# A change to a kernel

A Trainium2 kernel in raw Bass. Each change is traced through the code before it is run; then its result is given, and at the end why.

## The inputs

From the reference program:

~~~python
D_MODEL = 1024
BATCH = 1
SEQ = 512
DEPTH = 1
GRID_W = 64
CTX_LEN = 256
EPS = 1e-6
N_MOD = 6
SSD_EXPAND = 2
D_SSD = SSD_EXPAND * D_MODEL
SSD_HEADDIM = 64
SSD_HEADS = D_SSD // SSD_HEADDIM
SSD_GROUPS = 4
SSD_HPG = SSD_HEADS // SSD_GROUPS
SSD_STATE = 128
SSD_CONV = 3
SSD_CHUNK = 128
D_BC = SSD_GROUPS * SSD_STATE
D_XBC = D_SSD + 2 * D_BC
DT_MIN = 1e-3
DT_MAX = 1e-1
ATT_HEADS = 16
ATT_KV_HEADS = 4
ATT_GROUP = ATT_HEADS // ATT_KV_HEADS
ATT_HEADDIM = 64
WINDOW = 128
ATT_BLOCK = 128
D_Q = ATT_HEADS * ATT_HEADDIM
D_KV = ATT_KV_HEADS * ATT_HEADDIM
ROPE_BASE = 10000.0
D_FF = 2816
FFN_CONV = 3
N_BRANCH = 2
Z0 = 0
XBC0 = Z0 + D_SSD
DT0 = XBC0 + D_XBC
Q0 = DT0 + 2 * SSD_HEADS
K0 = Q0 + D_Q
V0 = K0 + D_KV
G0 = V0 + D_KV
D_IN = G0 + N_BRANCH * D_MODEL
CHUNK = 64
MEM_LEN = 256
NEG = -1e30
FOX_HEAD_DIM = 64
D_FOX = 3 * D_MODEL // 4
FOX_HEADS = D_FOX // FOX_HEAD_DIM
Q_BLOCK = 128
D_S5 = 3 * D_MODEL // 4
S5_GROUP = 16
S5_GROUPS = D_S5 // S5_GROUP
def setup_inputs(seed=0):
    out = dict(first_inputs(seed))
    for name, value in second_inputs(seed + 1).items():
        if name != "x":
            out[name + "_2"] = value
    return out
def setup_inputs(seed=0):
    import zlib
    import numpy as np
    out = dict(_drawn_inputs(seed))
    spreads = {}
    factors = {'ctx': 3.76,
     'b_mod': 5.101,
     'norm1_g': 4.253,
     'norm2_g': 3.496,
     'ssd_conv_b': 8.0,
     'ssd_d': 51.156,
     'ssd_norm_g': 6.457,
     'att_sink': 8.0,
     'ffn_conv_b': 8.0,
     'g_norm_2': 8.0,
     'g_mem_norm_2': 8.0,
     'g_final_2': 8.349,
     'b_merge_2': 41.701,
     'lam_re_2': 64.0,
     'lam_im_2': 64.0,
     'log_step_2': 62.712,
     's5_b_re_2': 64.0,
     's5_b_im_2': 64.0,
     's5_c_re_2': 64.0,
     's5_c_im_2': 64.0,
     'b_glu_2': 64.0}
    for name, (base, spread) in spreads.items():
        noise = np.random.default_rng([zlib.crc32(name.encode()), seed]).standard_normal(out[name].shape)
        drawn = base * np.exp(spread * noise) if base else spread * noise
        out[name] = __import__('jax').numpy.asarray(drawn.astype(out[name].dtype))
    for name, factor in factors.items():
        out[name] = (out[name] * factor).astype(out[name].dtype)
    return out
~~~

## The kernel

This version passes the check below. Parts that the changes do not touch are left out, as marked.

~~~python
from contextlib import ExitStack
import numpy as np
import concourse.bass as bass
from concourse import mybir
ALU = mybir.AluOpType
ACT = mybir.ActivationFunctionType
F32 = mybir.dt.float32
F32R = mybir.dt.float32r
BF16 = mybir.dt.bfloat16
AXX = mybir.AxisListType.X
P = 128
EPS = 1e-6
L = 512
# ... lines 14 to 36 left out
    def wait_ge(self, points):
        for name, v in points:
            if self.seen.get(name, 0) < v:
                self.seen[name] = v
                self.e.wait_ge(self.sems[name], v)
# ... lines 42 to 44 left out
    def __init__(self, table, sems, sem, name, engine=None, by=1):
        sems[name] = sem
        self.table, self.sem, self.name, self.engine, self.by, self.n = table, sem, name, engine, by, 0
    def mark(self, *events):
        self.n += self.by
        if self.engine is not None:
            self.engine.recent = (self.name, self.n)
        for k in events:
            self.table.points.setdefault(k, []).append((self.name, self.n))
        return self.sem, self.by
# ... lines 55 to 63 left out
        before, self.users[k] = self.users[k], use
# ... lines 65 to 77 left out
    at, done, out = [0] * len(tasks), [0.0] * len(tasks), []
# ... lines 79 to 185 left out
def fox_steps():
# ... lines 187 to 193 left out
    def fq(m):
        return [(SHARE["fq"], [("fq", m)]), (0.0, [("fqout", m)])]
    def gf(m):
        return [(SHARE["gf"], [("gf", m)]), (0.0, [("gfout", m)])]
    def qm(m):
# ... lines 199 to 303 left out
    (('modout', 0), ('mod', 0, 1)),
]
def order():
    o = steps()
# ... lines 308 to 314 stand in the diff
    o = [("init",), ("norm1",), ("bring",)] + a[0] + a[1] + [("total", "in"), ("root", "in")] + a[2] + a[3] + [("modt", 2)]
    o += b[0] + [("modsel", 2), ("modout", 2), ("rms", "in"), ("hv", 0), ("hv", 1)] + b[1] + b[2] + [("hv", 2)] + b[3] + [("modt", 0)]
    o += c[0] + [("modsel", 0), ("modout", 0), ("h1", 0), ("hv", 3)] + c[1] + [("h1", 1)] + c[2] + c[3] + [("modt", 3)]
    o += d[0] + [("modsel", 3), ("modout", 3), ("hv", 4), ("h1", 2)] + d[1] + [("hv", 5), ("h1", 3)] + d[2] + [("hv", 6)] + d[3] + [("modt", 1)]
# ... lines 319 to 338 left out
    for m in range(8):
        o += ahead["os", m] + [("os", m)] + behind["os", m] + {0: mem[0], 2: mem[1], 3: [("root", "mem")], 4: mem[2], 5: mem[3] + mem[4], 6: mem[5] + mem[6]}.get(m, [])
    for m in range(8):
        o += ahead["wout", m] + [("sums", "x1", m - 1)] * (m > 0) + [("wout", m)] + behind["wout", m]
# ... lines 343 to 346 left out
    o += sum(([("sums", "x2", m - 1)] * (m > 0) + [("down", m)] + [("memin",)] * (m == 1) + [("s5num",)] * (m == 3) for m in range(8)), [])
# ... lines 348 to 411 left out
    if g is None or s in DUO:
# ... lines 413 to 418 left out
        self.blocks, self.first, self.upto, self.pair, self.loads = [], {}, [], [], []
# ... lines 420 to 461 left out
        self.low = ["dve" if lo <= p < hi or p in own else "pool" for p in range(len(self.blocks))]
def program(nc, A, out, plan, before):
    ctx = ExitStack()
    with ctx:
        table, sems = Table(), {}
        def signal(name, engine=None, by=1):
            return Signal(table, sems, ctx.enter_context(nc.semaphore(name)), name, engine, by)
        def at(*event):
            return before.points[event] if before else []
# ... lines 471 to 477 left out
        PE, ACTE, DVE, POOL, SP = (Engine(e, sems, n) for e, n in (
            (nc.tensor, "PE"), (nc.scalar, "ACT"), (nc.vector, "DVE"), (nc.gpsimd, "POOL"), (nc.sync, "SP")))
# ... lines 480 to 482 left out
        w_high, x_high, a_moved, a_func, a_step = (signal(n, ACTE) for n in ("w_high", "x_high", "a_moved", "a_func", "a_step"))
        v_wlow, v_xlow, v_moved, v_made, v_step = (signal(n, DVE) for n in ("v_wlow", "v_xlow", "v_moved", "v_made", "v_step"))
        p_wlow, p_xlow, p_made, p_step = (signal(n, POOL) for n in ("p_wlow", "p_xlow", "p_made", "p_step"))
# ... lines 486 to 497 left out
        f_row = [signal(f"f_row{i}", by=16) for i in range(4)]
        swap_in = [signal(f"swap_in{i}", by=16) for i in range(2)]
        u_in = [signal(f"u_in{i}", by=16) for i in range(3)]
        def sbuf(name, shape, kb, dt=F32):
            return nc.alloc_sbuf_tensor_at(name, shape, dt, offset=384 + int(kb * 1024))
# ... lines 503 to 509 left out
        ps = ctx.enter_context(nc.psum_tensor("ps", [P, 8, 512], F32))
# ... lines 511 to 514 left out
        rows = small("rows", [P, 156])
# ... lines 516 to 531 left out
        ident, ones = C("ident"), C("ones")
# ... lines 533 to 586 left out
        hn_h, hn_l = sbuf("hn_h", [P, 8, LC], 178, F32R), sbuf("hn_l", [P, 8, LC], 186, F32R)
        mk0, mk = sbuf("mk0", [P, 4, LC], 194), sbuf("mk", [P, 4, LC], 102)
        mv = sbuf("mv", [P, 2, 512], 106)
        H_h, H_l = sbuf("H_h", [P, 8, L], 58, F32R), sbuf("H_l", [P, 8, L], 74, F32R)
# ... lines 591 to 604 stand in the diff
        apow, arev = sbuf("apow", [P, 2, 24, 9], 164), sbuf("arev", [P, 2, 24, 8], 165.75)
        cc, bbar = sbuf("cc", [P, 2, 24, 16], 167.25), sbuf("bbar", [P, 2, 24, 16], 170.25)
        z8, q8 = sbuf("z8", [P, 2, 24, 8], 173.5), sbuf("q8", [P, 2, 24, 8], 175)
        rot = sbuf("rot", [P, 2, 2, 256], 176.5)
# ... lines 609 to 666 left out
        def bank(use, ring, wide=1):
# ... lines 668 to 684 left out
        def bank_of(use):
            return slot("bank", use)
        def fscores(h, n):
            a = 128 if n == 1 else 0
            return ps[:, bank_of(("fscore", h, 0 if n == 1 else n)), a:a + (n + 1) * 128]
        def heads(x):
# ... lines 691 to 693 left out
        def head_scale(x):
            return x.unsqueeze(2).to_broadcast([P, 8, 64])
# ... lines 696 to 706 left out
            return n, i // 4, lo, hi, nw, 512 - nw * 128, nw * 128 + 257
        sq_ring = Ring(table, "sq", [0, 1])
        sq1_ring = Ring(table, "sq1", [0, 1, 2, 3])
# ... lines 710 to 716 stand in the diff
        NORM = {"in": (sq1, LT, 8, sq1_ring), "mem": (sqm, LC, 8, sqm_ring)}
        for n in ("x1", "x2", "x2f"):
            NORM[n] = (sq4, L, 8, sq4_ring)
        TOTAL = {"x1": ([accn[:, 0, :]], 4), "x2": ([accn[:, 0, :], accn[:, 1, :]], 4), "mem": ([sqm[:, 0, :]], 2)}
        parts_of = lambda n: ["x2", "x2f"] if n == "x2" else [n]
        def fence(engine, name):
            told = {"PE": [turned, ssd_done, sums_done] if name == "ssd" else [], "ACT": [x_high, a_moved, a_func, a_step], "DVE": [v_xlow, v_moved, v_made, v_step], "POOL": [p_xlow, p_made, p_step]}
# ... lines 724 to 727 left out
        def tensor_program():
# ... lines 729 to 736 left out
            def gemm(s):
# ... lines 738 to 740 left out
                for n, k0 in enumerate(range(0, kt, 8)):
# ... lines 742 to 744 left out
                    PE.wait_ge(at("high", p))
# ... lines 746 to 793 left out
            def token_major(s):
# ... lines 795 to 802 left out
                for k in range(8):
                    i = plan.pair[p + k // 4] % PAIRS
                    w = slice((k % 4) * 256, (k % 4 + 1) * 256)
                    if k % 4 == 0:
                        PE.wait_ge(at("high", p + k // 4))
# ... lines 808 to 817 left out
            for s in plan.order:
# ... lines 819 to 842 left out
                elif k == "duo":
                    two, q = s[1:3], s[3]
                    hi, lo = PAIR[gemm_of(two[0])[3]]
                    for x in two:
                        p = plan.first[x]
                        b = bank((x, 0), ring_of_gemms[0]) if q == 0 else bank_of((x, 0))
                        if q == 0:
                            PE.wait_ge(at("high", p))
# ... lines 851 to 1101 left out
                elif k == "score":
                    _, i, j = s
                    n, kv, lo, hi, nw, w0, Wd = window(i)
# ... lines 1105 to 1129 left out
                elif k == "pv":
                    i = s[1]
                    n, kv, lo, hi, nw, w0, Wd = window(i)
# ... lines 1133 to 1162 left out
                elif k == "s5x":
                    m = s[1]
                    b = bank(s, (2,))
                    PE.wait_ge(at("B rows", m, 0) + at("B rows", m, 1))
# ... lines 1167 to 1187 left out
                elif k == "fl":
                    narrow(s, 12, "H", LAT)
                elif k == "fscore":
                    _, h, n = s
                    if h == 0 and n == 0:
# ... lines 1193 to 1205 stand in the diff
                    _, h, kb = s
                    b = bank(s, OLDEST)
                    for n in range(kb, 4):
# ... lines 1209 to 1222 left out
                elif k == "mscore":
                    _, h, n = s
                    b = bank(s, OLDEST)
                    PE.wait_ge(at("qm", h))
# ... lines 1227 to 1250 left out
        def scalar_program():
            e = ACTE.e
            def split_high(upto):
                while high[0] < len(plan.split_at) and plan.split_at[high[0]] < upto:
# ... lines 1255 to 1259 left out
                    elif high[0] >= PAIRS:
                        ACTE.wait_ge(at("used", plan.split_at[high[0] - PAIRS]))
                    o = halves(i)[:, :, 0:64] if p == plan.first["dt", 0] else home(p)[0]
                    x = raww[:, p % RAWS, 0:n]
                    e.copy(o, x.rearrange("p (k c) -> p k c", c=64) if p == plan.first["dt", 0] else x).then_inc(*w_high.mark(("high", p)))
                    high[0] += 1
            high = [0]
# ... lines 1267 to 1276 left out
            def high_part(x, k, src, *made):
                ACTE.wait_ge(list(made))
                dst = PAIR[x][0](k)
                e.copy(as_time(dst) if len(src.shape) == 3 else dst, src).then_inc(*x_high.mark(("high part", x, k)))
# ... lines 1281 to 1294 left out
            for t, s in enumerate(plan.order):
# ... lines 1296 to 1305 left out
                elif k == "modt":
                    j = s[1]
                    ACTE.wait_ge(at("modulation", j))
                    if j not in (2, 4):
                        ACTE.wait_ge(at("modulation turned", {0: 2, 3: 0, 1: 3}.get(j, j - 1)))
                    e.copy((mrow if j < 4 else mrow2)[:, :], ps[:, bank_of(("mod", j)), 0:128]).then_inc(*a_step.mark(("modulation rows", j)))
                elif k == "h1":
# ... lines 1313 to 1316 left out
                    e.activation(hT_h[:, j, 0:L], v[:, 0:L], ACT.Identity, bias=modS[:, j, 0:1]).then_inc(*x_high.mark(("high part", "hT", j)))
                    e.activation(hT_h[:, j, L:LT], v[:, L:LT], ACT.Identity, bias=modS[:, j, 1:2]).then_inc(*x_high.mark(("high part", "hT", j)))
                elif k == "dt":
                    if s[1] == 0:
                        for t0, t1 in ALL:
                            ACTE.wait_ge(at("gemm", s, t0))
                            e.copy(dtT[:, t0:t1], ps[:, bank_of((s, t0)), 0:t1 - t0]).then_inc(
                                *a_moved.mark(("out of", (s, t0)), ("dt rows",)))
                    elif s[1] == 1:
                        ACTE.wait_ge(at("row constants"))
                        e.activation(rows[:, 64:128], rows[:, 64:128], ACT.Exp).then_inc(*a_func.mark(("a",)))
# ... lines 1328 to 1425 left out
                elif k == "tmout":
# ... lines 1427 to 1433 left out
                    e.copy(d[:, c, q * 256:(q + 1) * 256], ps[:, bank_of(("tm",) + s[1:]), 0:256]).then_inc(
                        *a_moved.mark(("out of", ("tm",) + s[1:]), ("token major", name, q, c)))
                elif k == "kout":
                    m = s[1]
                    ACTE.wait_ge(at("group read", 2))
                    for t0, t1 in ALL:
                        ACTE.wait_ge(at("gemm", ("k", m), t0))
                        e.copy(kT[:, m - 8, t0:t1], ps[:, bank_of((("k", m), t0)), 0:t1 - t0]).then_inc(
                            *a_moved.mark(("out of", (("k", m), t0)), ("q raw", m)))
                elif k == "rms":
                    if s[1] == "y":
                        ACTE.wait_ge(at("spread", "rms", "y"))
                        e.mul(rstd[:, :], ps[:, bank_of(("rms", "y")), :], 0.25).then_inc(*a_moved.mark(("rstd y",), ("out of", ("rms", "y"))))
# ... lines 1447 to 1455 left out
                elif k == "qout":
# ... lines 1457 to 1459 left out
                    e.mul(raw[:, i, :], ps[:, bank_of((src, 0)), :], 0.125).then_inc(*a_moved.mark(("out of", (src, 0)), ("q raw", m)))
                elif k == "kst":
# ... lines 1462 to 1464 left out
                    for half in (0, 1):
                        e.copy(kst[kv][0][64 * half:64 * half + 64, :], kT[r, kv // 2, :]).then_inc(*x_high.mark(("k high", kv)))
                elif k == "qrot" and s[1] < 8:
# ... lines 1468 to 1472 left out
                    for half in (0, 1):
                        r = slice(64 * half, 64 * half + 64)
                        e.copy(qst[m // 2 % 2][2 * (m % 2) + half][r, :], raw[r, slot("raw", m), :]).then_inc(*x_high.mark(("q high", m)))
                elif k == "score":
                    _, i, j = s
                    n, kv, lo, hi, nw, w0, Wd = window(i)
# ... lines 1479 to 1483 left out
                elif k == "pt":
                    _, i, kb = s
                    if kb % 2 == 0:
# ... lines 1487 to 1489 left out
                        e.copy(PT[:, kb, :, :].rearrange("p a b -> p (a b)"), ps[:, bank_of(s), :]).then_inc(*a_moved.mark(("PT", i, kb), ("out of", s)))
# ... lines 1491 to 1516 left out
                elif k == "h2":
                    j = s[1]
                    ACTE.wait_ge(at("h2 made", j))
                    e.activation(h2_h[:, j, :], vt2[:, slot("vt2", j), :], ACT.Identity, bias=modS[:, 24 + j, 0:1]).then_inc(*x_high.mark(("high part", "h2", j)))
# ... lines 1521 to 1546 left out
                elif k == "mkout":
                    m, src = s[1], ("mk", s[1])
                    ACTE.wait_ge(at("gemm", src, 0))
                    e.copy(mk0[:, m, :], ps[:, bank_of((src, 0)), 0:LC]).then_inc(*a_moved.mark(("out of", (src, 0)), ("mk", m)))
# ... lines 1551 to 1562 left out
                elif k == "u":
                    m = s[1]
                    ACTE.wait_ge(at("gemm", s, 0))
                    if m >= 2:
                        ACTE.wait_ge(at("u stored", m - 2))
# ... lines 1568 to 1582 stand in the diff
                elif k == "s5g":
                    m = s[1]
                    for q in (0, 1):
                        ACTE.wait_ge(at("B turned", m, q))
                        if m:
                            ACTE.wait_ge(at("driven", m - 1))
                        e.copy(Gx[:, q, :, :].rearrange("p a b -> p (a b)"), ps[:, bank_of((s, q)), :]).then_inc(
                            *a_moved.mark(("out of", (s, q)), ("B rows", m, q)))
# ... lines 1591 to 1601 left out
                elif k == "fscore":
# ... lines 1603 to 1606 left out
                    exp_row(frow(hb, n), fscores(h, n), smf[:, 4 * hb + n, :], ("fexps", h, n),
                            at("frow max", h, 1 if n == 0 else n), *{0: (), 1: (("out of", ("fscore", h, 0)),)}.get(n, (("out of", s),)))
# ... lines 1609 to 1613 left out
                elif k == "fpt":
                    _, h, kb = s
                    if kb % 2 == 0:
# ... lines 1617 to 1621 left out
                        e.copy(fcol(h, kb), ps[:, bank_of(s), kb * 128:L]).then_inc(*a_moved.mark(("fPT", h, kb), ("out of", s)))
                elif k == "fout":
                    j = s[1]
                    ACTE.wait_ge(at("fattended", j))
                    e.copy(yf[:, j, :], ps[:, bank_of(("fpv", j)), :]).then_inc(*a_moved.mark(("out of", ("fpv", j)), ("fox", j)))
# ... lines 1627 to 1632 left out
                elif k == "qmout":
                    m, src = s[1], ("qm", s[1])
                    ACTE.wait_ge(at("gemm", src, 0))
                    e.mul(ym[:, m, :], ps[:, bank_of((src, 0)), :], float(128) ** -0.5).then_inc(*a_moved.mark(("out of", (src, 0)), ("qm", m)))
# ... lines 1637 to 1653 left out
                elif k == "mpt":
# ... lines 1655 to 1658 left out
                    e.copy(PTm[:, kb, :], ps[:, bank_of(s), :]).then_inc(*a_moved.mark(("mPT", h, kb), ("out of", s)))
# ... lines 1660 to 1697 left out
                elif k == "xturn":
                    _, half, c = s
                    ACTE.wait_ge(at("x turned by rows", half, c))
                    if half:
                        ACTE.wait_ge(at("x row kept", 0, c))
                    e.copy(xrow[:, c, :], ps[:, bank_of(s), :]).then_inc(*a_moved.mark(("out of", s), ("x row", half, c)))
# ... lines 1704 to 1723 left out
        def vector_program():
# ... lines 1725 to 1735 left out
            low = [0]
            def after_last():
                DVE.wait_ge(DVE.here())
# ... lines 1739 to 1767 left out
            def rms(n):
                nb = {"in": 6, "mem": 2}.get(n, 4)
                sums = nst[:, 8, :]
                DVE.wait_ge(at("sum", n))
                after_last()
                if n != "y":
                    sums = ps[:, bank_of(("stat", n)), :]
# ... lines 1775 to 1836 left out
            def scores_row(i, j):
                Wd = window(i)[6]
# ... lines 1839 to 1908 left out
            for t, s in enumerate(plan.order):
# ... lines 1910 to 2177 left out
                elif k == "score":
                    _, i, j = s
                    n, kv, lo, hi, nw, w0, Wd = window(i)
# ... lines 2181 to 2336 left out
                elif k == "s5bar":
# ... lines 2338 to 2346 left out
                    e.memset(Hp[:, :, :, :, :], 0.0).then_inc(*v_made.mark(("B bar",)))
# ... lines 2348 to 2369 left out
                elif k == "s5rot":
# ... lines 2371 to 2379 left out
                    e.tensor_tensor(W_(0).rearrange("p (q c) -> p q c", q=2), x.rearrange("p (q c) -> p q c", q=2),
                                    tre.unsqueeze(1).to_broadcast([P, 2, 256]), ALU.mult).then_inc(*v_step.mark())
# ... lines 2382 to 2385 left out
                    e.tensor_tensor(half(W_(2), 1), half(W_(0), 1), half(W_(1), 1), ALU.subtract).then_inc(*v_step.mark(("inputs turned", m)))
# ... lines 2387 to 2391 left out
                elif k == "s5back":
# ... lines 2393 to 2395 left out
                    e.tensor_tensor(W_(0).rearrange("p (q c) -> p q c", q=2), W_(3).rearrange("p (q c) -> p q c", q=2),
                                    tre.unsqueeze(1).to_broadcast([P, 2, 256]), ALU.mult).then_inc(*v_step.mark())
                    e.tensor_tensor(half(W_(1), 0), half(W_(3), 1), tim, ALU.mult).then_inc(*v_step.mark())
                    e.tensor_tensor(half(W_(1), 1), half(W_(3), 0), tim, ALU.mult).then_inc(*v_step.mark(("turns read", m)))
                elif k == "s5hp":
# ... lines 2401 to 2405 left out
                    for q, (name, op) in enumerate((("re", ALU.subtract), ("im", ALU.add))):
# ... lines 2407 to 2425 left out
                elif k == "fl":
                    DVE.wait_ge(at("gemm", s, 0))
                    e.tensor_scalar(ffs[:, 3, :], ps[0:12, bank_of((s, 0)), :], -1.0, V("bfc")[0:12, :], ALU.mult, ALU.subtract).then_inc(
                        *v_moved.mark(("out of", (s, 0)), ("forget logits",)))
                elif k == "forget":
                    fu, fw, fn, fl = (ffs[:, i, :] for i in range(4))
# ... lines 2432 to 2439 stand in the diff
                    if n < 2:
                        if n == 0:
                            for i in (0, 1):
                                row_max(fscores(h, i), smf[:, 4 * hb + i, :], at("fscores", h, 1), ("frow max", h, i))
                    else:
                        row_max(fscores(h, n), smf[:, 4 * hb + n, :], at("fscores", h, n), ("frow max", h, n))
# ... lines 2446 to 2459 left out
                elif k == "gfout":
                    m, src = s[1], ("gf", s[1])
# ... lines 2462 to 2465 left out
                    e.tensor_tensor(yf[:, m, :], x, yf[:, m, :], ALU.mult).then_inc(*v_made.mark(("free", "sq", src)))
# ... lines 2467 to 2486 left out
                elif k == "mpv":
# ... lines 2488 to 2490 left out
                    e.tensor_tensor(ym[:, h, :], ym[:, h, :], ps[:, bank_of(s), :], ALU.mult).then_inc(*v_made.mark(("out of", s)))
# ... lines 2492 to 2499 left out
                elif k == "glu":
# ... lines 2501 to 2506 left out
                    e.tensor_tensor(as_time(sg5[:, m, :]), in_time(m), as_time(sg5[:, m, :]), ALU.mult).then_inc(*v_made.mark(("y5 gated", m)))
# ... lines 2508 to 2531 left out
                elif k == "tile":
# ... lines 2533 to 2542 left out
                    for h in (0, 1):
                        DVE.wait_ge(at("row sum", c, h))
# ... lines 2545 to 2559 left out
                    e.scalar_tensor_tensor(out=r, in0=a, scalar=1.5, in1=r0, op0=ALU.add, op1=ALU.mult).then_inc(*v_made.mark(("root", "x4", c)))
                    after_last()
                    e.tensor_scalar(X2[:, c, 512:1024], X2[:, c, 512:1024], r, None, ALU.mult).then_inc(*v_step.mark(("result", c, 1)))
        def pool_program():
            e = POOL.e
            low = [0]
            def split_low(upto):
                while low[0] < min(upto, len(plan.blocks)):
# ... lines 2568 to 2572 left out
                    POOL.wait_ge(at("high", p))
# ... lines 2574 to 2576 left out
                    if n == 1024:
                        e.tensor_tensor(o[:, 0:512], x[:, 0:512], h[:, 0:512].bitcast(F32), ALU.subtract).then_inc(*p_wlow.mark(("first half", p)))
                        e.tensor_tensor(o[:, 512:1024], x[:, 512:1024], h[:, 512:1024].bitcast(F32), ALU.subtract).then_inc(
                            *p_wlow.mark(("split", p), ("raw free", p)))
                        continue
                    e.tensor_tensor(o, x, h.bitcast(F32), ALU.subtract).then_inc(*p_wlow.mark(("first half", p), ("split", p), ("raw free", p)))
            def after_last():
                POOL.wait_ge(POOL.here())
            def first_root(n, nb, row):
                POOL.wait_ge(at("mean square", n))
                e.tensor_tensor(nst[:, row + 1, 0:nb], nst[:, row, 0:nb], power[:, :].to_broadcast([P, nb]), ALU.pow).then_inc(
                    *p_step.mark(("first root", n)))
                if n in ("x1", "x2"):
                    POOL.wait_ge(at("root", n))
            def low_part(x, k, src, *events):
                POOL.wait_ge(at("high part", x, k))
# ... lines 2593 to 2595 left out
                e.tensor_tensor(l, src, h, ALU.subtract).then_inc(*p_xlow.mark(("pair", x, k), *events))
            for t, s in enumerate(plan.order):
                k = s[0]
                split_low(plan.upto[t])
                if k == "init":
                    e.memset(power[:, :], -0.5).then_inc(*p_step.mark())
                    after_last()
                elif k == "fence":
                    fence(POOL, s[1])
                    if s[1] != "two":
                        others(POOL, s[1])
# ... lines 2607 to 2616 stand in the diff
                    first_root(n, {"in": 6, "mem": 2, "x2": 8}.get(n, 4), 0)
                elif k == "tile":
                    c = s[1]
                    POOL.wait_ge(at("mean square", "x4", c))
                    e.tensor_tensor(nst[:, 1, c:c + 1], nst[:, 0, c:c + 1], power[:, :], ALU.pow).then_inc(*p_step.mark(("first root", "x4", c)))
                elif k == "state" and s[3] and s[2] == 1:
# ... lines 2623 to 2627 left out
                    POOL.wait_ge(at("sums stored"))
# ... lines 2629 to 2631 left out
                    e.tensor_tensor(heads(stt_[:, i % 2, :]), heads(last), head_scale(etot[:, c, h0:h0 + 8]), ALU.mult).then_inc(
                        *p_made.mark(("decayed", g, d, n)))
                elif k == "kst" and s[1]:
                    kv = s[1]
                    r = slice(kv % 2 * 64, kv % 2 * 64 + 64)
                    POOL.wait_ge(at("k high", kv))
                    after_last()
                    for half in (0, 1):
                        e.tensor_tensor(kst[kv][1][64 * half:64 * half + 64, :], kT[r, kv // 2, :], kst[kv][0][r, :].bitcast(F32), ALU.subtract).then_inc(
                            *p_made.mark(("k stacked", kv)))
                        after_last()
                elif k == "qrot" and s[1] < 8:
                    m = s[1]
                    POOL.wait_ge(at("q high", m))
                    after_last()
                    for half in (0, 1):
                        r, o = slice(64 * half, 64 * half + 64), slice(64 - 64 * half, 128 - 64 * half)
                        x = qst[m // 2 % 2][2 * (m % 2) + half]
                        e.tensor_tensor(x[o, :], raw[r, slot("raw", m), :], x[r, :].bitcast(F32), ALU.subtract).then_inc(
# ... lines 2651 to 2661 left out
                elif k == "s5tab":
# ... lines 2663 to 2673 left out
                    e.tensor_tensor(o(0), f(0), a(0), ALU.mult).then_inc(*p_step.mark())
                    e.tensor_tensor(tmp, f(1), a(1), ALU.mult).then_inc(*p_step.mark())
                    after_last()
                    e.tensor_tensor(o(0), o(0), tmp, ALU.subtract).then_inc(*p_step.mark(("B powers", m, 0)))
                    e.tensor_tensor(o(1), f(0), a(1), ALU.mult).then_inc(*p_step.mark())
                    after_last()
                    e.tensor_tensor(tmp, f(1), a(0), ALU.mult).then_inc(*p_step.mark())
                    after_last()
                    e.tensor_tensor(o(1), o(1), tmp, ALU.add).then_inc(*p_step.mark(("B powers", m, 1)))
# ... lines 2683 to 2689 left out
                    else:
                        e.memset(magm[:, m, :, :, 0], 0.0).then_inc(*p_step.mark())
                    after_last()
                    e.tensor_tensor(r(0), zz(0), qq(0), ALU.mult).then_inc(*p_step.mark())
                    e.tensor_tensor(tmp, zz(1), qq(1), ALU.mult).then_inc(*p_step.mark())
                    after_last()
                    e.tensor_tensor(r(0), r(0), tmp, ALU.subtract).then_inc(*p_step.mark())
                    e.tensor_tensor(r(1), zz(0), qq(1), ALU.mult).then_inc(*p_step.mark())
                    after_last()
                    e.tensor_tensor(tmp, zz(1), qq(0), ALU.mult).then_inc(*p_step.mark())
                    after_last()
                    e.tensor_tensor(r(1), r(1), tmp, ALU.add).then_inc(*p_step.mark())
                    for q in (0, 1):
                        e.tensor_copy(magm[:, m % 2, q, :, 1:64], pk_[:, 4, n].unsqueeze(2).to_broadcast([P, 4, 63])).then_inc(
                            *p_step.mark(*[("turns", m)] * q))
                elif k == "s5q":
# ... lines 2706 to 2713 left out
                    e.tensor_tensor(Qc[:, 0], pair(0), a(0), ALU.mult).then_inc(*p_step.mark())
                    after_last()
                    e.tensor_tensor(tmp, pair(1), a(1), ALU.mult).then_inc(*p_step.mark())
                    after_last()
                    e.tensor_tensor(Qc[:, 0], Qc[:, 0], tmp, ALU.add).then_inc(*p_step.mark())
                    e.tensor_tensor(Qc[:, 1], pair(1), a(0), ALU.mult).then_inc(*p_step.mark())
                    after_last()
                    e.tensor_tensor(tmp, pair(0), a(1), ALU.mult).then_inc(*p_step.mark())
                    after_last()
                    e.tensor_tensor(Qc[:, 1], Qc[:, 1], tmp, ALU.subtract).then_inc(*p_step.mark(("C powers", m)))
# ... lines 2724 to 2738 left out
        def sync_program():
# ... lines 2740 to 2749 left out
            def turn_halves(m):
                x = raw[:, slot("raw", m), :] if m < 8 else kT[:, m - 8, 0:L]
                i = take(SP, rt_ring, m)
                SP.wait_ge(at("q raw", m))
                for p in range(0, 128, 32):
                    e.dma_start(rt[p ^ 32:(p ^ 32) + 32, i, :], x[p:p + 32, :]).then_inc(*swap_in[i].mark(*[("swapped", m)] * (p == 96)))
            def load_weights(upto):
                while loaded[0] < min(upto, len(plan.blocks)):
# ... lines 2758 to 2760 left out
                    if p >= RAWS:
                        SP.wait_ge(at("raw free", p - RAWS))
                    e.dma_start(raww[:, p % RAWS, 0:n], piece(key)).then_inc(*w_in[p % RAWS].mark(("landed", p)))
            for t, s in enumerate(plan.order):
                k = s[0]
                if k == "init":
# ... lines 2767 to 2773 left out
                    e.dma_start(rows[:, :], A["rows"]).then_inc(*row_in.mark(("row constants",)))
# ... lines 2775 to 2780 left out
                elif k == "load" and s[1] < 16:
                    n = s[1]
                    g, c = n // 4, n % 4
                    SP.wait_ge(at("sums stored"))
                    if n >= 2:
                        SP.wait_ge(at("y", (n - 2) // 4, (n - 2) % 4))
                    for d in (0, 1):
                        i = 2 * (n % 2) + d
                        e.dma_start(ec[:, i, :, :, :].rearrange("p q r t -> p q (r t)"),
                                    csd[c, d, :, g * 8:g * 8 + 8, :].rearrange("q r t -> q (r t)").unsqueeze(0).to_broadcast([P, 2, 1024])).then_inc(
# ... lines 2791 to 2796 left out
                elif k == "rope":
                    SP.wait_ge(at("group read", 3) + at("y kept", 3))
# ... lines 2799 to 2802 left out
                elif k == "piece":
                    p = s[1]
                    SP.wait_ge(at("piece weighed", p - 3) if p >= 3 else at("pair", "qp", 2 * p + 2) + at("pair", "qp", 2 * p + 3))
                    e.dma_start(modr[:, p % 3, :], A["w_mod"][4 + p // 4, p % 4, :, 0:1024]).then_inc(*modr_in[p % 3].mark(("piece landed", p)))
                elif k == "memload":
                    SP.wait_ge(at("gemm", ("oa", 7), 0))
                    e.dma_start(hm[:, :, :], A["memT"]).then_inc(*mem_in.mark(("memory in",)))
                elif k == "memback":
                    for m in range(4):
                        SP.wait_ge(at("mk", m))
                    SP.wait_ge(at("gemm", ("down", 7), 0))
                    e.dma_start(mk[:, :, :], mk0[:, :, :]).then_inc(*kv_back.mark(("memory back",)))
                elif k == "memout":
                    for j in range(8):
                        SP.wait_ge(at("pair", "hm", j))
                    for i, x in enumerate((hm_h, hm_l)):
                        e.dma_start(A["hsc"][i], x[:, :, :].bitcast(F32)).then_inc(*hm_out.mark(*[("memory kept",)] * i))
                elif k == "memin":
                    SP.wait_ge(at("memory kept"))
                    for m in (18, 19, 20, 21):
                        SP.wait_ge(at("free", "ua", m) + at("free", "ua", 22 + m))
                        SP.wait_ge(at("pair", "pr", m))
                    for i, x in enumerate((hn_h, hn_l)):
                        e.dma_start(x[:, :, :].bitcast(F32), A["hsc"][i]).then_inc(*hm_in.mark(*[("memory again",)] * i))
                elif k == "xturn":
                    _, half, c = s
                    SP.wait_ge(at("x row", half, c))
                    e.dma_start(A["xsc"][:, c, half * 512:half * 512 + 512], xrow[:, c, :]).then_inc(
                        *spill_out[c].mark(("x row kept", half, c), *[("x kept",)] * half))
                elif k == "s5load":
                    others(SP, "two")
                    SP.wait_ge(at("x read"))
# ... lines 2835 to 2837 left out
                elif k == "u":
                    m = s[1]
                    SP.wait_ge(at("u", m))
                    e.dma_start(A["ud"][m].rearrange("g c t j -> (g c) (t j)"), uT[:, m % 2, :]).then_inc(*u_out[m % 2].mark(("u stored", m)))
                elif k == "s5u":
                    m = s[1]
                    SP.wait_ge(at("u stored", m))
                    if m >= 3:
                        SP.wait_ge(at("s5 out", m - 3))
# ... lines 2847 to 2849 left out
                elif k == "s5k":
                    m = s[1]
                    SP.wait_ge(at("kernel out", m))
                    e.dma_start(A["kd"][m], Kt[:, m % 2, :]).then_inc(*k_out.mark(("kernel stored", m)))
                    SP.wait_ge(at("kernel stored", m))
                    if m:
                        SP.wait_ge(at("s5 out", m - 1))
                    else:
                        SP.wait_ge(at("no kernel"))
# ... lines 2859 to 2862 left out
                elif k == "s5y":
                    m = s[1]
                    SP.wait_ge(at("s5 y", m))
                    for t in range(8):
# ... lines 2867 to 2882 stand in the diff
                    SP.wait_ge(at("y5 stored", 4) + at("y5 stored", 5))
                    e.dma_start(ysv[:, :, :], A["yd"].rearrange("m g c t j -> (g c) m (t j)")).then_inc(*y5_in.mark(("y5 back",)))
                elif k == "xback":
                    others(SP, "glu")
                    SP.wait_ge(at("y5 gated", 5))
                    e.dma_start(X2[:, :, :], A["xsc"]).then_inc(*x_back.mark(("x back",)))
                    e.dma_start(gains[:, :], A["gains"].to_broadcast([P, 1024])).then_inc(*gain_in.mark(("gains",)))
                elif k == "tile":
                    c = s[1]
                    for h in (0, 1):
                        SP.wait_ge(at("result", c, h))
# ... lines 2894 to 2896 left out
            SP.wait_ge(o_out.so_far())
# ... lines 2898 to 2903 left out
def kernel(**inputs):
    import numpy as _np
# ... lines 2906 to 2908 left out
    I = {k: _np.asarray(v) for k, v in inputs.items()}
    arr = {}
    def blocks(w):
        k, n = w.shape
        return _np.ascontiguousarray(w.reshape(k // 128, 128, n // 128, 128).transpose(2, 1, 0, 3).reshape(n // 128, 128, k))
    def wide(w):
        k, n = w.shape
        return _np.ascontiguousarray(w.reshape(2, 4, 128, n // 256, 256).transpose(3, 0, 2, 1, 4).reshape(n // 256, 2, 128, 1024))
    def feat(x):
        t, n = x.shape
        return _np.ascontiguousarray(x.T.reshape(n // 128, 128, t).transpose(1, 0, 2))
    def cols(v):
        return v.reshape(-1, 128).T
# ... lines 2922 to 2924 left out
    arr["w_mod"] = _np.ascontiguousarray(I["w_mod"][0].reshape(4, 2, 128, 12, 512).transpose(3, 0, 2, 1, 4).reshape(12, 4, 128, 1024))
# ... lines 2926 to 2928 left out
    arr["w_dt"] = _np.ascontiguousarray(w[:, 5120:5184].reshape(8, 128, 64).transpose(1, 0, 2).reshape(128, 512))
    halves = _np.concatenate([_np.arange(a, a + 16) for a in (0, 32, 16, 48)])
    arr["w_qk"] = blocks(w[:, 5184:6464].reshape(1024, 20, 64)[:, :, halves].reshape(1024, 1280))
    arr["w_v"] = wide(w[:, 6464:6720])
    arr["w_g"] = blocks(w[:, 6720:8768])
    arr["w_os"] = blocks(I["w_o_ssd"][0])
    arr["w_oa"] = blocks(I["w_o_att"][0])
    arr["w_out"] = blocks(I["w_out"][0])
# ... lines 2937 to 2943 stand in the diff
    arr["w_u"] = blocks(w[:, 3084:3852])
    arr["w_gs"] = blocks(w[:, 3852:4620])
    arr["w_qm"] = blocks(w[:, 4620:5132])
    arr["w_gm"] = blocks(w[:, 5132:5644])
# ... lines 2948 to 2955 left out
    arr["w_out2"] = _np.ascontiguousarray(I["w_out_2"][0].reshape(8, 128, 1024))
    arr["gains"] = _np.ascontiguousarray(I["g_final_2"].reshape(1, 1024))
    cw, fw = I["ssd_conv_w"][0], I["ffn_conv_w"][0]
    cc = _np.stack([I["c"][0], I["c_ctx"]], axis=-1)
    vec = {
# ... lines 2961 to 2964 left out
        "gm": cols(I["g_mem_norm_2"][0]), "gf": cols(I["g_final_2"]), "bmerge": cols(I["b_merge_2"][0]),
        "bglu": cols(I["b_glu_2"][0]), "lre": cols(I["lam_re_2"][0]),
        "lim": cols(I["lam_im_2"][0]), "lstep": cols(_np.repeat(I["log_step_2"][0], 64)),
        "dsk": cols(_np.repeat(I["ssd_d"][0], 64)),
        "bfc": cols(_np.pad(I["b_forget_2"][0], (0, 116))),
        "c": cc.reshape(8, 128, 2).transpose(1, 0, 2).reshape(128, 16),
    }
    arr["vecs"] = _np.ascontiguousarray(_np.concatenate([vec[n] for n, _ in VECS], axis=1))
    r = _np.concatenate([I["ssd_dt_bias"][0].reshape(-1), I["ssd_a_log"][0].reshape(-1), I["att_sink"][0], I["b_forget_2"][0]])
    arr["rows"] = _np.ascontiguousarray(_np.broadcast_to(r, (128, r.size)))
    def pairs(re, im):
        x = _np.stack([re, im]).reshape(2, 24, 2, 64, 16)
# ... lines 2977 to 3011 left out
~~~

## The check

Each version is built for the chip and then run in the instruction-level simulator with its race detector on. The run must end, and the outputs must be finite and agree with the reference within bounds. A version can fail by a data race, a semaphore race, a deadlock, NaN or inf, wrong values, a read of memory that it has not written, or a refusal by the build. The simulator fills memory that was never written with NaN and refuses most reads of bytes that still belong to an earlier tile.

## Change 1, to the kernel above

~~~diff
--- before.py
+++ after.py
@@ -308,7 +308,23 @@
     for step, other in AHEAD_OF:
         o.remove(step)
         o.insert(o.index(other), step)
-    return o
+    return head_by_head(o)
+def head_by_head(o):
+    heads = {0: 0, 6: 1, 7: 2, 2: 3, 8: 4, 3: 5, 9: 6, 4: 7, 10: 8, 5: 9, 11: 10}
+    out = []
+    for s in o:
+        if s in (("u", 5), ("fqout", 1), ("gf", 3), ("gfout", 3), ("qm", 1), ("qmout", 0), ("qmout", 1), ("qmout", 2)):
+            continue
+        if s == ("fq", 1):
+            out.append(("u", 5))
+        elif s[0] in ("fq", "fqout"):
+            out.append((s[0], heads[s[1]]))
+            if s == ("fq", 0):
+                out.append(("frows",))
+        else:
+            out += {("qm", 0): [("fq", 11), ("fqout", 11), ("gf", 3), ("gfout", 3)], ("qm", 2): [("qm", 0), ("qmout", 0), ("qm", 1), ("qmout", 1)],
+                    ("qm", 3): [("qm", 2), ("qmout", 2), s]}.get(s, [s])
+    return out
 def steps():
     mod = lambda j: [[("mod", j, n)] for n in range(4)]
     a, b, c, d = mod(2), mod(0), mod(3), mod(1)
@@ -591,14 +607,14 @@
         vt3 = sbuf("vt3", [P, 2, L], 90)
         yf = sbuf("yf", [P, 6, L], 90)
         ym = sbuf("ym", [P, 4, L], 114)
-        qk = sbuf("qk", [P, 2, 4, L], 114)
+        qk = sbuf("qk", [P, 2, 4, L], 114, F32R)
         vf = sbuf("vf", [P, 4, 768], 134)
         Pf = sbuf("Pf", [P, 2, 1280], 146)
         ffs = sbuf("ffs", [12, 4, L], 146)
         PTf = sbuf("PTf", [P, 1280], 156)
         PTg = [sbuf("PTg", [P, 896], 130), sbuf("PTh", [P, 384], 50)]
         smf = sbuf("smf", [P, 8, 4], 161)
-        FT = sbuf("FT", [12, L], 162)
+        FT = sbuf("FT", [44, L], 162, F32R)
         uT = sbuf("uT", [P, 2, L], 50)
         Kt, bpad = sbuf("Kt", [P, 2, 128], 110), sbuf("bpad", [P, 2, 4, 2, 16], 111)
         y8 = [sbuf("y8a", [P, L], 112), sbuf("y8b", [P, L], 221.25)]
@@ -710,7 +726,8 @@
         sqm_ring = Ring(table, "sqm", list(range(8)))
         sq4_ring = Ring(table, "sq4", [0, 1, 2, 3])
         frow = lambda hb, n: Pf[:, hb, n * (n + 1) * 64:(n + 1) * (n + 2) * 64]
-        fqk = lambda h, i: qk[:, h // 2 % 2, 2 * i + h % 2, :]
+        fqk = lambda h, i: qk[:, h % 2, i, :]
+        Q_STACK, Q_HIGH, K_TWICE, K_LOW = 0, 1, 2, 3
         def fcol(h, kb):
             o, n = (4 * kb - kb * (kb - 1) // 2) * 128, (4 - kb) * 128
             return PTf[:, o:o + n] if h % 2 == 0 else PTg[0][:, o:o + n] if kb < 2 else PTg[1][:, o - 896:o - 896 + n]
@@ -1193,13 +1210,14 @@
                         ring_of_gemms[0] = OLDEST
                     if n != 1:
                         b = bank(s, OLDEST)
-                        PE.wait_ge(at("fq", h // 2))
-                        PE.wait_ge(at("fq", 6 + h // 2))
+                        PE.wait_ge(at("fk high", h))
+                        PE.wait_ge(at("fq low", h))
                         PE.wait_ge(at("forget row", h))
                         PE.wait_ge(at("rows of ones"))
                     for i, a in {0: ((0, 0), (1, 128)), 1: (), 2: ((2, 0),), 3: ((3, 0),)}[n]:
                         Wd = (i + 1) * 128
-                        e.matmul(ps[:, b, a:a + Wd], fqk(h, 0)[:, i * 128:(i + 1) * 128], fqk(h, 1)[:, 0:Wd], start=True, stop=False)
+                        e.matmul(ps[:, b, a:a + Wd], fqk(h, Q_STACK)[:, i * 128:(i + 1) * 128], fqk(h, K_TWICE)[:, 0:Wd], start=True, stop=False)
+                        e.matmul(ps[:, b, a:a + Wd], fqk(h, Q_HIGH)[:, i * 128:(i + 1) * 128], fqk(h, K_LOW)[:, 0:Wd], start=False, stop=False)
                         e.matmul(ps[:, b, a + i * 128:a + Wd], maskb[:, 0, :], maskb[:, 2, :], start=False, stop=True).then_inc(
                             *scores_done.mark(("fscores", h, i)))
                 elif k == "fpt":
@@ -1568,15 +1586,18 @@
                     e.copy(uT[:, m % 2, :].rearrange("p (t j) -> p j t", j=64), as_time(ps[:, bank_of((s, 0)), :])).then_inc(
                         *a_moved.mark(("out of", (s, 0)), ("u", m)))
                 elif k == "fqout":
-                    m, src = s[1], ("fq", s[1])
-                    i, b = m // 6, bank_of((src, 0))
+                    h, src = s[1], ("fq", s[1])
+                    b = bank_of((src, 0))
                     ACTE.wait_ge(at("gemm", src, 0))
-                    if m % 6 >= 2:
-                        for h in (2 * (m % 6) - 4, 2 * (m % 6) - 3):
-                            ACTE.wait_ge(at("fscores", h, 3))
-                    for h in (0, 1):
-                        e.mul(fqk(2 * (m % 6) + h, i)[0:64, :], ps[64 * h:64 * h + 64, b, :], 1.0 if i else 0.125).then_inc(
-                            *a_moved.mark(*[("out of", (src, 0)), ("fq", m)] * h))
+                    if h >= 2:
+                        ACTE.wait_ge(at("fscores", h - 2, 3))
+                    e.mul(fqk(h, Q_STACK)[0:64, :], ps[0:64, b, :], 0.125).then_inc(*x_high.mark())
+                    e.mul(fqk(h, Q_HIGH)[64:128, :], ps[0:64, b, :], 0.125).then_inc(*x_high.mark(("fq high", h)))
+                    e.copy(fqk(h, K_TWICE)[64:128, :], ps[64:128, b, :]).then_inc(*x_high.mark())
+                    e.copy(fqk(h, K_TWICE)[0:64, :], ps[64:128, b, :]).then_inc(*x_high.mark(("fk high", h), ("out of", (src, 0))))
+                elif k == "frows":
+                    ACTE.wait_ge(at("forget sums"))
+                    e.copy(FT[0:12, :], ffs[:, 2, :]).then_inc(*x_high.mark(("forget high",)))
                 elif k == "forget":
                     fu, fw, fn, fl = (ffs[:, i, :] for i in range(4))
                     softplus("forget", fl, fu, fw, fn)
@@ -2432,8 +2453,20 @@
                     DVE.wait_ge(at("forget logits"))
                     softplus("forget", fl, fu, fw, fn)
                     after_last()
-                    e.tensor_tensor_scan(FT[:, :], ones[0:12, 0:1].to_broadcast([12, L]), fl, 0.0, ALU.mult, ALU.add).then_inc(
+                    e.tensor_tensor_scan(fn, ones[0:12, 0:1].to_broadcast([12, L]), fl, 0.0, ALU.mult, ALU.add).then_inc(
                         *v_made.mark(("forget sums",)))
+                elif k == "frows":
+                    DVE.wait_ge(at("forget high"))
+                    e.tensor_tensor(FT[32:44, :], ffs[:, 2, :], FT[0:12, :].bitcast(F32), ALU.subtract).then_inc(*v_made.mark(("forget rows",)))
+                elif k == "fqout":
+                    h, src = s[1], ("fq", s[1])
+                    b = bank_of((src, 0))
+                    DVE.wait_ge(at("fq high", h))
+                    e.scalar_tensor_tensor(out=fqk(h, Q_STACK)[64:128, :], in0=ps[0:64, b, :], scalar=0.125, in1=fqk(h, Q_STACK)[0:64, :].bitcast(F32),
+                                           op0=ALU.mult, op1=ALU.subtract).then_inc(*v_xlow.mark())
+                    DVE.wait_ge(at("fk high", h))
+                    e.tensor_tensor(fqk(h, K_LOW)[64:128, :], ps[64:128, b, :], fqk(h, K_TWICE)[64:128, :].bitcast(F32), ALU.subtract).then_inc(
+                        *v_xlow.mark(("fq low", h), ("out of", (src, 0))))
                 elif k == "fscore":
                     _, h, n = s
                     hb = h % 2
@@ -2607,10 +2640,12 @@
                 elif s == ("u", 0):
                     POOL.wait_ge(at("gemm", ("down", 7), 0))
                     after_last()
-                    e.memset(qk[64:128, :, :, :].rearrange("p a b c -> p (a b c)"), 0.0).then_inc(*p_step.mark())
-                    after_last()
-                    for i in (0, 1):
-                        e.memset(qk[64:65, i, 0:2, :].rearrange("p b c -> p (b c)"), 1.0).then_inc(*p_made.mark(*[("rows of ones",)] * i))
+                    for h in (0, 1):
+                        e.memset(fqk(h, Q_HIGH)[0:64, :].bitcast(F32), 0.0).then_inc(*p_step.mark())
+                        e.memset(fqk(h, K_LOW)[0:64, :].bitcast(F32), 0.0).then_inc(*p_step.mark())
+                    after_last()
+                    for h in (0, 1):
+                        e.memset(fqk(h, Q_HIGH)[0:2, :].bitcast(F32), 1.0).then_inc(*p_made.mark(*[("rows of ones",)] * h))
                         after_last()
                 elif k == "root" or k == "rms" and s[1] not in ("y", "mem", "in", "x1", "x2"):
                     n = s[1]
@@ -2867,16 +2902,16 @@
                         e.dma_start(A["yd"][m, :, :, t, :].rearrange("g c j -> c g j"),
                                     y8[m % 2][16 * t:16 * t + 16, :].rearrange("c (g j) -> c g j", j=64)).then_inc(
                             *y5_out[m % 2].mark(*[("y5 stored", m)] * (t == 7)))
-                elif k in ("forget", "fqout"):
-                    m = s[1] if k == "fqout" else 0
-                    if k == "forget":
-                        SP.wait_ge(at("forget sums"))
+                elif k == "frows" or k == "fqout" and s[1] >= 2:
+                    if k == "frows":
+                        SP.wait_ge(at("forget rows"))
                         SP.wait_ge(at("rows of ones"))
-                    if k == "forget" or 0 < m < 6:
-                        for h in (2 * m, 2 * m + 1):
-                            if h >= 4:
-                                SP.wait_ge(at("fscores", h - 4, 3))
-                            e.dma_start(fqk(h, 1)[64:65, :], FT[h:h + 1, :]).then_inc(*f_row[h % 4].mark(("forget row", h)))
+                    for h in (0, 1) if k == "frows" else (s[1],):
+                        if h >= 2:
+                            SP.wait_ge(at("fscores", h - 2, 3))
+                        for i in (0, 1):
+                            e.dma_start(fqk(h, K_LOW)[i:i + 1, :].bitcast(F32), FT[32 * i + h:32 * i + h + 1, :].bitcast(F32)).then_inc(
+                                *f_row[h % 4].mark(*[("forget row", h)] * i))
                 elif k == "yin":
                     for m in range(6):
                         SP.wait_ge(at("fattended", m))
@@ -2937,7 +2972,7 @@
     arr["w_up"] = blocks(I["w_up"][0])
     arr["w_down"] = blocks(I["w_down"][0])
     w = I["w_in_2"][0]
-    arr["w_fqk"] = blocks(w[:, 0:1536])
+    arr["w_fqk"] = blocks(_np.concatenate([w[:, 0:768].reshape(1024, 12, 64), w[:, 768:1536].reshape(1024, 12, 64)], axis=2).reshape(1024, 1536))
     arr["w_fv"] = wide(w[:, 1536:2304])
     arr["w_fl"] = _np.ascontiguousarray(w[:, 2304:2316].reshape(8, 128, 12).transpose(1, 0, 2).reshape(128, 96))
     arr["w_gf"] = blocks(w[:, 2316:3084])
~~~

### Trace

1. Hunks in order.
 - `order()` now ends in `head_by_head(o)`: twelve `fq` gemms become one per head, a step `("frows",)` is added, and `u 5`, `gf 3`, `qm 0..2` move.
 - `qk` (114 KB) becomes F32R. `FT` (162 KB) becomes `[44, L]` F32R.
 - `fqk(h, i)` becomes `qk[:, h % 2, i, :]`.
 - PE `fscore`: three matmuls per block, waiting on `fk high` and `fq low`.
 - ACT: `fqout` rewritten, `frows` added.
 - DVE: scan goes to `fn`; `frows` and `fqout` added.
 - POOL: memsets at `("u", 0)` changed.
 - SP: two row DMAs per head on `f_row[h % 4]`.
 - Host: `w_fqk` interleaved per head.

2. Order rewrite. The keys of `heads` are 0, 6, 7, 2, 8, 3, 9, 4, 10, 5, 11, giving heads 0 to 10. `fq 1` becomes `u 5` and `fqout 1` is dropped. Head 11 is emitted at the old place of `qm 0`. At `qm 2` come `qm 0, qmout 0, qm 1, qmout 1`; at `qm 3` come `qm 2, qmout 2, qm 3`; `qmout 3` keeps its place. Each of the twelve heads, and each `gf` and `qm` step, thus appears once. No step is lost.

3. Host weights. `w[:, 0:768].reshape(1024, 12, 64)` joined on axis 2 with the k half gives [1024, 12, 128], then 1536 columns. Block h holds q of head h in outputs 0..63 and k in 64..127. This fits `ps[0:64]` as q and `ps[64:128]` as k.

4. Space. `qk` is 2·4·512·4 = 16 KiB, as before, ending at 130. `FT` is 2 KiB per partition, still ending at 164, where `apow` starts. Only FT's partition count grows, and the added rows 12..43 keep the same byte columns. Earlier tenants of those columns are in left-out lines.

5. Arithmetic. Matmul one contracts `Q_STACK` (high over low q) with `K_TWICE` (k high twice): qh·kh + ql·kh. Matmul two contracts `Q_HIGH` with `K_LOW`: rows 64..127 give qh·kl, rows 0 and 1 are ones times F high and F low, and rows 2..63 are zero by zero. Only ql·kl is dropped, which is tiny. `start=True` is on the first, `stop=True` on the mask matmul, so no group is cut. Blocks 0 and 1 share a bank at columns 0 and 128 but run one group after the other, and the first is complete before the second's start clears bits. The values are sound.

6. Who fills each row for head 0? `Q_STACK` 0:64 and `Q_HIGH` 64:128 by ACT from `ps[0:64]`; `K_TWICE` both halves by ACT from `ps[64:128]`; `Q_STACK` 64:128 and `K_LOW` 64:128 by DVE; `Q_HIGH` 0:64 and `K_LOW` 0:64 by POOL; `K_LOW` 0:2 by DMA. All 128 rows of all four planes have a writer in both slots. No unwritten read remains here.

7. Do ACT and DVE collide on the bank? DVE waits `fq high`, the second ACT count, then reads `ps[0:64]`, while ACT may be copying `ps[64:128]`. The Trainium skill's PSUM page says engines collide per bank and 32-partition quadrant, and that different quadrants of one bank run clean. Quadrants 0-1 against 2-3 are disjoint. DVE then waits `fk high`, the fourth ACT count, before touching `ps[64:128]`. The split of waits is exact.

8. Is the bank released early? `("out of", (src, 0))` is marked by ACT's fourth op and again by DVE's second. `setdefault(k, []).append` keeps both points, so a wait on the event covers both engines. The reuse is ordered.

9. PE side. `fk high` covers all four ACT writes, since ScalarE is strict FIFO and its increments accumulate on `x_high`; `fq low` covers both DVE writes on `v_xlow`. `forget row` and `rows of ones` cover the rest.

10. Slot reuse, head 2 in slot 0. ACT waits `("fscores", 0, 3)`; DVE is behind `fq high` of head 2, hence behind the same wait; SP waits `("fscores", h - 2, 3)` itself. Provided `fscore 3` is a head's last score, TensorE's in-order completion puts all of its scores before the overwrite. Head 11 waits on head 9 in the same way.

11. Could head 2 deadlock? Old `fqout 7` had no such wait (7 % 6 = 1); now ACT waits on head 0's scores. If that step stood before `fscore 0`, PE would still need only three banks for it (blocks 0 and 1 share one) before ACT had to move. The placement is in lines left out. Old `fqout 2` and `fqout 8` both waited on heads 0 and 1; the new heads 3 and 4 wait on heads 1 and 2. The shift by one, with `u 5` filling the gap, matches a load one head ahead. No printed cycle.

12. Does `ym` (114..122) tread on `qk`? It covers slot 0, that is even heads, and head 10 is the last. `qmout` waits only on `gemm`, so `qm 0` must follow `fscore 10` on PE. The rewrite moves `qm 0` to the old `qm 2` place, after head 11's load at `qm 0`. Where `fscore 10` lies is left out, but the delay answers this overlap; old last tenant of that half was head 9.

13. Forget rows. The scan writes `fn = ffs[:, 2, :]` after `after_last()`. ACT copies it to `FT[0:12]` after `forget sums`; DVE subtracts into `FT[32:44]` after `forget high`, its two SBUF inputs both starting at partition 0. `ffs` lies at 146..154 under `Pf` (146..156): does an exp overwrite it before it is read? Head 0's exp follows its scores, which follow `forget row 0`, which follows SP's wait on `forget rows`, after both reads. Later heads' row DMAs read FT, outside `Pf`. `frows` sits just after `fq 0`; were `forget` later, ACT would block, but its place is left out.

14. Row DMAs. Two increments of 16 on `f_row[h % 4]`, event on the second; the wait value is the full sum, 32 for head 0. Head 4 reuses that semaphore only after `fscores(2, 3)`, and PE has passed head 0's wait by then. WAW with the memset is closed by SP's wait on `rows of ones`. Sources `FT[h]` and `FT[32 + h]` reach 43, inside 44.

15. POOL memset. Zeros go to rows 0:64, `after_last()`, then ones to 0:2 of `Q_HIGH`. The guard `gemm ("down", 7)` formerly protected rows 64:128 of the same bytes. Bitcasts to F32 write exact 0 and 1. F32R planes filled through a bitcast also occur in `memin`, though by DMA.

16. Operand legality. Starts are 0, 32 and 64; `scalar_tensor_tensor` takes one PSUM and one SBUF input; both SBUF/PSUM pairs start in the same partition. POOL touches no PSUM.

17. Forecast. Nothing printed fails. The riskiest access is DVE's read of `ps[0:64]` beside ACT's copies, closed by `DVE.wait_ge(at("fq high", h))` and the quadrant split. What remains open is step placement in left-out lines for `frows`, head 2 and `qm 0`, where a deadlock or race could hide. A pass is the likelier result.

Verdict before the run: it passes the check (chance of passing: 74 in 100).

### Result

The version passed the check. It also gave the right result on a Trainium2 chip.

## Why change 1 passed

A near version failed with a data race:

~~~text
PsumBankConflict: PSUM bank conflict (core 0): DVE READ(ps) and the earlier Activation READ(ps) both use PSUM bank 0, partitions 0-31, and nothing orders them: the earlier instruction is Activation instruction #1184 and engine DVE is only synchronized with Activation instructions through #1182.
Prior Instruction I-14082 : ACT Activation out=[dt.float32r@qk_164_set+262656:[[4096, 64], [1, 512]]] in=[dt.float32@ps_set:[[4096, 64], [1, 512]], 0, 0.125, 0] func=ActivationFunctionType.Identity  update:S[x_high]++1
[cut]
~~~

From that version to this one:

~~~diff
--- before.py
+++ after.py
@@ -314,5 +314,5 @@
     out = []
     for s in o:
-        if s == ("u", 5) or s == ("fqout", 1):
+        if s in (("u", 5), ("fqout", 1), ("gf", 3), ("gfout", 3), ("qm", 1), ("qmout", 0), ("qmout", 1), ("qmout", 2)):
             continue
         if s == ("fq", 1):
@@ -323,7 +323,6 @@
                 out.append(("frows",))
         else:
-            if s == ("qm", 0):
-                out += [("fq", 11), ("fqout", 11)]
-            out.append(s)
+            out += {("qm", 0): [("fq", 11), ("fqout", 11), ("gf", 3), ("gfout", 3)], ("qm", 2): [("qm", 0), ("qmout", 0), ("qm", 1), ("qmout", 1)],
+                    ("qm", 3): [("qm", 2), ("qmout", 2), s]}.get(s, [s])
     return out
 def steps():
@@ -1212,5 +1211,5 @@
                     if n != 1:
                         b = bank(s, OLDEST)
-                        PE.wait_ge(at("fq copies", h))
+                        PE.wait_ge(at("fk high", h))
                         PE.wait_ge(at("fq low", h))
                         PE.wait_ge(at("forget row", h))
@@ -1593,8 +1592,8 @@
                     if h >= 2:
                         ACTE.wait_ge(at("fscores", h - 2, 3))
-                    e.mul(fqk(h, Q_STACK)[0:64, :], ps[0:64, b, :], 0.125).then_inc(*x_high.mark(("fq high", h)))
-                    e.copy(fqk(h, K_TWICE)[64:128, :], ps[64:128, b, :]).then_inc(*x_high.mark(("fk high", h)))
-                    e.mul(fqk(h, Q_HIGH)[64:128, :], ps[0:64, b, :], 0.125).then_inc(*x_high.mark())
-                    e.copy(fqk(h, K_TWICE)[0:64, :], ps[64:128, b, :]).then_inc(*x_high.mark(("fq copies", h), ("out of", (src, 0))))
+                    e.mul(fqk(h, Q_STACK)[0:64, :], ps[0:64, b, :], 0.125).then_inc(*x_high.mark())
+                    e.mul(fqk(h, Q_HIGH)[64:128, :], ps[0:64, b, :], 0.125).then_inc(*x_high.mark(("fq high", h)))
+                    e.copy(fqk(h, K_TWICE)[64:128, :], ps[64:128, b, :]).then_inc(*x_high.mark())
+                    e.copy(fqk(h, K_TWICE)[0:64, :], ps[64:128, b, :]).then_inc(*x_high.mark(("fk high", h), ("out of", (src, 0))))
                 elif k == "frows":
                     ACTE.wait_ge(at("forget sums"))
~~~

Each head's gemm leaves q in `ps[0:64]` and k in `ps[64:128]` of one bank, and both ACT and DVE read them. The easy break is DVE's `scalar_tensor_tensor` on `ps[0:64]` beside an ACT read of the same partitions.

In the near version `fq high` was marked on ACT's first `mul`, while the `mul` into `fqk(h, Q_HIGH)[64:128, :]`, which also reads `ps[0:64]`, came third. The message names that instruction: output offset 262656 = 64·4096 + 512, plane 1 of slot 0 from partition 64. DVE was synchronized only through #1182, likely the first `mul`, and the conflict is #1184. The DVE instruction is not named; partitions 0-31 make it likely the `scalar_tensor_tensor`.

Here both reads of `ps[0:64]` come first and `("fq high", h)` sits on the second. DVE therefore starts when ACT has only `ps[64:128]` left, and it takes that half after `DVE.wait_ge(at("fk high", h))`, marked on the fourth. The near version had the same gap on `ps[64:128]`: `fk high` sat on ACT's second operation, while the fourth still read that half. PE's wait follows the renamed mark. The first two hunks also move `gf 3` and `qm 0..2`; that puts no order between ACT and DVE inside one `fqout`, so the moved marks are what remove this conflict.

The message shows it for two reads, and the Trainium skill's PSUM page gives the rule: two engines on one bank and 32-partition quadrant collide, reads against reads included; other quadrants of that bank are free.

The trace in hindsight. The forecast was right. Step 7 decided it: `fq high` is the second ACT count and `fk high` the fourth, so the two engines never read one quadrant of the bank at the same time. Step 8 closes the bank's release, with `out of` marked by both engines.



Steps 4, 10, 11, 12 and 13 rested on left-out lines: earlier tenants of FT's columns, which score of a head comes last, the place of head 2's load, of `fscore` 10 before `qm 0`, and of `forget` before `frows`. Step 11's three-bank argument was a guess. The simulator pass settles these for the order that was built: no deadlock and no race was reported. The separate chip run shows a right result there.

To carry over. When two engines read one PSUM bank after a change, list each engine's reads by 32-partition quadrant and check that the awaited mark covers the other engine's last read of that quadrant, not only its first.
